# The opening phase of the first half, rewritten as one routine with explicit program order on three engines

A Trainium2 kernel in Tile, reviewed for correctness before it was run.

## The reference

~~~python
import jax, jax.numpy as jnp
from jax import lax
import numpy as np
D_MODEL = 1024
BATCH = 1
SEQ = 1024
DEPTH = 1
DEC_BATCH = 8
DEC_SEQ = 4
PAST_LEN = 8192
PAGE_SIZE = 128
LRU_BW = 128
D_RNN = (4 * D_MODEL // 3) // LRU_BW * LRU_BW
LRU_BLOCKS = D_RNN // LRU_BW
CONV_W = 4
LRU_C = 8.0
GLA_HEADS = 4
GLA_DK_TOTAL = D_MODEL // 2
GLA_DV_TOTAL = D_MODEL
GLA_DK = GLA_DK_TOTAL // GLA_HEADS
GLA_DV = GLA_DV_TOTAL // GLA_HEADS
GLA_RANK = 16
GLA_TAU = 16.0
GLA_CHUNK = 16
D_FF = ((8 * D_MODEL // 3 + 255) // 256) * 256
EPS = 1e-6
IN_SIZES = (D_RNN, D_RNN, GLA_DK_TOTAL, GLA_DK_TOTAL, GLA_DV_TOTAL, GLA_DV_TOTAL, GLA_RANK, D_MODEL, D_MODEL)
N_IN = sum(IN_SIZES)
kernel_name = "hybrid_rglru_gla_adaln_decode_step"
def _rmsnorm(x, g):
    xf = x.astype(jnp.float32)
    return xf * lax.rsqrt(jnp.mean(xf * xf, axis=-1, keepdims=True) + EPS) * g.astype(jnp.float32)
def _lin_combine(e1, e2):
    a1, b1 = e1
    a2, b2 = e2
    return a1 * a2, a2 * b1 + b2
def _causal_conv(u, buf, w, b):
    xa = jnp.concatenate([buf.astype(jnp.float32), u], axis=1)
    T = u.shape[1]
    out = b.astype(jnp.float32)
    for i in range(CONV_W):
        out = out + xa[:, i:i + T] * w[i].astype(jnp.float32)
    return out, xa[:, -(CONV_W - 1):]
def _rg_lru(xc, h0, wa, ba, wx, bx, lam):
    B, T, _ = xc.shape
    xb = xc.reshape(B, T, LRU_BLOCKS, LRU_BW)
    r = jax.nn.sigmoid(jnp.einsum('btnw,nwv->btnv', xb, wa.astype(jnp.float32)).reshape(B, T, D_RNN) + ba)
    i = jax.nn.sigmoid(jnp.einsum('btnw,nwv->btnv', xb, wx.astype(jnp.float32)).reshape(B, T, D_RNN) + bx)
    log_a = -LRU_C * jax.nn.softplus(-lam.astype(jnp.float32)) * r
    a = jnp.exp(log_a)
    b = jnp.sqrt(-jnp.expm1(2.0 * log_a)) * (i * xc)
    b = b.at[:, 0].add(a[:, 0] * h0.astype(jnp.float32))
    _, h = lax.associative_scan(_lin_combine, (a, b), axis=1)
    return h, h[:, -1]
def _gla_chunked(q, k, v, g, S0):
    B, T, H, K = q.shape
    V = v.shape[-1]
    C = min(GLA_CHUNK, T)
    n = -(-T // C)
    pad = n * C - T
    def blocks(z):
        z = jnp.pad(z, ((0, 0), (0, pad), (0, 0), (0, 0)))
        return z.reshape(B, n, C, H, z.shape[-1]).transpose(1, 0, 3, 2, 4)
    mask = jnp.tril(jnp.ones((C, C), dtype=bool))[:, :, None]
    def step(S, inp):
        qc, kc, vc, gc = inp
        bc = jnp.cumsum(gc, axis=2)
        decay = jnp.exp(jnp.where(mask, bc[:, :, :, None, :] - bc[:, :, None, :, :], -jnp.inf))
        att = jnp.einsum('bhik,bhjk,bhijk->bhij', qc, kc, decay)
        o = jnp.einsum('bhij,bhjv->bhiv', att, vc) + jnp.einsum('bhik,bhkv->bhiv', qc * jnp.exp(bc), S)
        b_last = bc[:, :, -1:, :]
        S = jnp.exp(b_last[:, :, 0, :])[..., None] * S + jnp.einsum('bhjk,bhjv->bhkv', kc * jnp.exp(b_last - bc), vc)
        return S, o
    S_T, o = lax.scan(step, S0.astype(jnp.float32), (blocks(q), blocks(k), blocks(v), blocks(g)))
    o = o.transpose(1, 0, 3, 2, 4).reshape(B, n * C, H, V)[:, :T]
    return o, S_T
def _layer(x, c, conv_buf, h0, S0, norm1_g, norm2_g, ada_w, ada_b, w_in, conv_w, conv_b,
           lru_wa, lru_ba, lru_wx, lru_bx, lru_lambda, gla_wa2, gla_ba, gla_norm_g,
           proj_a, proj_b, w_out, ffn_w1, ffn_w2):
    B, T, _ = x.shape
    mod = jax.nn.silu(c.astype(jnp.float32)) @ ada_w + ada_b
    sh1, sc1, gt1, sh2, sc2, gt2 = jnp.split(mod[:, None, :], 6, axis=-1)
    h = _rmsnorm(x, norm1_g) * (1.0 + sc1) + sh1
    u = h @ w_in
    idx = [int(s) for s in np.cumsum(IN_SIZES)[:-1]]
    u_x, u_g, u_q, u_k, u_v, u_r, u_lr, u_ga, u_gb = jnp.split(u, idx, axis=-1)
    xc, new_conv = _causal_conv(u_x, conv_buf, conv_w, conv_b)
    h_lru, h_T = _rg_lru(xc, h0, lru_wa, lru_ba, lru_wx, lru_bx, lru_lambda)
    y_a = h_lru * jax.nn.gelu(u_g)
    q = u_q.reshape(B, T, GLA_HEADS, GLA_DK) * (GLA_DK ** -0.5)
    k = u_k.reshape(B, T, GLA_HEADS, GLA_DK)
    v = u_v.reshape(B, T, GLA_HEADS, GLA_DV)
    g = (jax.nn.log_sigmoid(u_lr @ gla_wa2 + gla_ba) / GLA_TAU).reshape(B, T, GLA_HEADS, GLA_DK)
    o, S_T = _gla_chunked(q, k, v, g, S0)
    o = o * lax.rsqrt(jnp.mean(o * o, axis=-1, keepdims=True) + EPS) * gla_norm_g.reshape(GLA_HEADS, GLA_DV)
    y_b = o.reshape(B, T, GLA_DV_TOTAL) * jax.nn.silu(u_r)
    m = jax.nn.sigmoid(u_ga) * (y_a @ proj_a) + jax.nn.sigmoid(u_gb) * (y_b @ proj_b)
    x = (x + gt1 * (m @ w_out)).astype(x.dtype)
    h2 = _rmsnorm(x, norm2_g) * (1.0 + sc2) + sh2
    f1, f2 = jnp.split(h2 @ ffn_w1, 2, axis=-1)
    x = (x + gt2 * ((jax.nn.silu(f1) * f2) @ ffn_w2)).astype(x.dtype)
    return x, new_conv.astype(x.dtype), h_T.astype(x.dtype), S_T.astype(x.dtype)
def setup_inputs(seed: int = 0) -> dict:
    key = jax.random.key(seed)
    ks = jax.random.split(key, 32)
    nrm = jax.random.normal
    D = D_MODEL
    u = jax.random.uniform(ks[20], (DEPTH, D_RNN), minval=0.9, maxval=0.999)
    s = u ** (1.0 / LRU_C)
    lru_lambda = jnp.log(s) - jnp.log1p(-s)
    return {
        "x_prompt": nrm(ks[0], (BATCH, SEQ, D)),
        "x_sample": nrm(ks[1], (DEC_BATCH, DEC_SEQ, D)),
        "c_prompt": nrm(ks[2], (BATCH, D)),
        "c_sample": nrm(ks[3], (DEC_BATCH, D)),
        "state_conv": nrm(ks[4], (DEPTH, DEC_BATCH, CONV_W - 1, D_RNN)) * 0.5,
        "state_lru": nrm(ks[5], (DEPTH, DEC_BATCH, D_RNN)) * 0.5,
        "state_gla": nrm(ks[6], (DEPTH, DEC_BATCH, GLA_HEADS, GLA_DK, GLA_DV)) * 0.3,
        "norm1_g": 1.0 + 0.05 * nrm(ks[7], (DEPTH, D)),
        "norm2_g": 1.0 + 0.05 * nrm(ks[8], (DEPTH, D)),
        "ada_w": nrm(ks[9], (DEPTH, D, 6 * D)) * (0.3 * D ** -0.5),
        "ada_b": 0.05 * nrm(ks[10], (DEPTH, 6 * D)),
        "w_in": nrm(ks[11], (DEPTH, D, N_IN)) * D ** -0.5,
        "conv_w": nrm(ks[12], (DEPTH, CONV_W, D_RNN)) * CONV_W ** -0.5,
        "conv_b": 0.02 * nrm(ks[13], (DEPTH, D_RNN)),
        "lru_wa": nrm(ks[14], (DEPTH, LRU_BLOCKS, LRU_BW, LRU_BW)) * LRU_BW ** -0.5,
        "lru_ba": 0.02 * nrm(ks[15], (DEPTH, D_RNN)),
        "lru_wx": nrm(ks[16], (DEPTH, LRU_BLOCKS, LRU_BW, LRU_BW)) * LRU_BW ** -0.5,
        "lru_bx": 0.02 * nrm(ks[17], (DEPTH, D_RNN)),
        "lru_lambda": lru_lambda,
        "gla_wa2": nrm(ks[18], (DEPTH, GLA_RANK, GLA_DK_TOTAL)) * GLA_RANK ** -0.5,
        "gla_ba": 1.0 + 0.1 * nrm(ks[19], (DEPTH, GLA_DK_TOTAL)),
        "gla_norm_g": 1.0 + 0.05 * nrm(ks[21], (DEPTH, GLA_DV_TOTAL)),
        "proj_a": nrm(ks[22], (DEPTH, D_RNN, D)) * D_RNN ** -0.5,
        "proj_b": nrm(ks[23], (DEPTH, GLA_DV_TOTAL, D)) * GLA_DV_TOTAL ** -0.5,
        "w_out": nrm(ks[24], (DEPTH, D, D)) * D ** -0.5,
        "ffn_w1": nrm(ks[25], (DEPTH, D, 2 * D_FF)) * D ** -0.5,
        "ffn_w2": nrm(ks[26], (DEPTH, D_FF, D)) * D_FF ** -0.5,
        "final_g": 1.0 + 0.05 * nrm(ks[27], (D,)),
    }
def reference(x_prompt, x_sample, c_prompt, c_sample, state_conv, state_lru, state_gla,
              norm1_g, norm2_g, ada_w, ada_b, w_in, conv_w, conv_b, lru_wa, lru_ba, lru_wx, lru_bx,
              lru_lambda, gla_wa2, gla_ba, gla_norm_g, proj_a, proj_b, w_out, ffn_w1, ffn_w2, final_g):
    Bp = x_prompt.shape[0]
    dt = x_prompt.dtype
    xp, xs = x_prompt, x_sample
    conv_p, lru_p, gla_p, conv_s, lru_s, gla_s = [], [], [], [], [], []
    for l in range(DEPTH):
        p = (norm1_g[l], norm2_g[l], ada_w[l], ada_b[l], w_in[l], conv_w[l], conv_b[l],
             lru_wa[l], lru_ba[l], lru_wx[l], lru_bx[l], lru_lambda[l], gla_wa2[l], gla_ba[l],
             gla_norm_g[l], proj_a[l], proj_b[l], w_out[l], ffn_w1[l], ffn_w2[l])
        xp, cb, hT, ST = _layer(xp, c_prompt,
                                jnp.zeros((Bp, CONV_W - 1, D_RNN), dt),
                                jnp.zeros((Bp, D_RNN), dt),
                                jnp.zeros((Bp, GLA_HEADS, GLA_DK, GLA_DV), dt), *p)
        conv_p.append(cb); lru_p.append(hT); gla_p.append(ST)
        xs, cb, hT, ST = _layer(xs, c_sample, state_conv[l], state_lru[l], state_gla[l], *p)
        conv_s.append(cb); lru_s.append(hT); gla_s.append(ST)
    y_prompt = _rmsnorm(xp, final_g).astype(x_prompt.dtype)
    y_sample = _rmsnorm(xs, final_g).astype(x_sample.dtype)
    return (y_prompt, y_sample, jnp.stack(conv_p), jnp.stack(lru_p), jnp.stack(gla_p),
            jnp.stack(conv_s), jnp.stack(lru_s), jnp.stack(gla_s))
_drawn_inputs = setup_inputs
def setup_inputs(seed=0):
    import zlib
    import numpy as np
    out = dict(_drawn_inputs(seed))
    spreads = {}
    factors = {'norm2_g': 6.706, 'lru_ba': 8.0, 'lru_bx': 7.561, 'gla_norm_g': 8.0}
    for name, (base, spread) in spreads.items():
        noise = np.random.default_rng([zlib.crc32(name.encode()), seed]).standard_normal(out[name].shape)
        drawn = base * np.exp(spread * noise) if base else spread * noise
        out[name] = __import__('jax').numpy.asarray(drawn.astype(out[name].dtype))
    for name, factor in factors.items():
        out[name] = (out[name] * factor).astype(out[name].dtype)
    return out
~~~

## The kernel before

This version passed the check below.

Parts that the change does not touch are left out, as marked.

~~~python
from contextlib import ExitStack
import concourse.bass as bass
import concourse.tile as tile
from concourse import mybir
from concourse._compat import with_exitstack
F32 = mybir.dt.float32
F32R = mybir.dt.float32r
I32 = mybir.dt.int32
AF = mybir.ActivationFunctionType
OP = mybir.AluOpType
AX = mybir.AxisListType
PSUM = bass.MemoryType.PSUM
P = 128
D = 1024
KD = 8
NR = 10
NH = 4
NF = 22
NB = 8
TS = 4
HP = 512
NS = NB * TS
WID = (HP, HP + NS)
CHUNKS = ([(0, HP)], [(0, 272), (272, 272)])
LEVELS = (64, 32, 16, 8, 4, 2, 1)
EPS = 1e-6
EARLY = 4
AHEAD = 70
def starts_of(w):
    return [min(i, w - P) for i in range(0, w, P)]
GSPLIT = (6, 5)
V_N1, V_N2, V_ADAB, V_CW, V_CB = 0, 8, 16, 64, 104
V_BA, V_BX, V_LAM, V_GBA, V_GN, V_FG = 114, 124, 134, 144, 148, 156
V_TOT = 164
T_UX, T_UG, T_Q, T_K, T_V, T_R, T_GA, T_GB = 0, 10, 20, 24, 28, 36, 44, 52
def bc(ap, shape):
    return ap.to_broadcast(shape)
@with_exitstack
def hybrid_layer(ctx, tc, I, O):
    nc = tc.nc
    pe, act, dve, pool, sp = nc.tensor, nc.scalar, nc.vector, nc.gpsimd, nc.sync
    held_order = [True]
    def keep(ins):
        if held_order[0]:
            tc.keep_in_program_order(ins)
    cp = ctx.enter_context(tc.tile_pool(name="cp", bufs=1))
    wp = ctx.enter_context(tc.tile_pool(name="wp", bufs=3))
    hp = ctx.enter_context(tc.tile_pool(name="hp", bufs=8))
    sbig = ctx.enter_context(tc.tile_pool(name="sbig", bufs=17))
    xp = ctx.enter_context(tc.tile_pool(name="xp", bufs=8))
    tp = ctx.enter_context(tc.tile_pool(name="tp", bufs=6))
    axp = ctx.enter_context(tc.tile_pool(name="axp", bufs=2, space=PSUM))
    def S(name, dt=F32):
        return sbig.tile([P, 2 * 544], dt, tag="S", name=name)
    def T(name, w=544):
        return tp.tile([P, w], F32, tag="t", name=name)
    def ACC(name):
        return tp.tile([P, 544], F32, tag="acc", name="acc" + name, bufs=2)
    mmp = ExitStack()
    mmk = [0, None]
    def mm_pool(banks):
        mmp.close()
        mmk[:] = banks, mmp.enter_context(tc.tile_pool(name=f"mm{banks}", bufs=6 // banks, space=PSUM))
    def mm(name):
        return mmk[1].tile([P, mmk[0], 512], F32, tag="mm", name=name)
    def ax(name):
        return axp.tile([P, 512], F32, tag="ax", name=name)
    ct = cp.tile([P, KD, 9], F32, name="ct")
    sp.dma_start(ct, I["cT"])
    vec = cp.tile([P, V_TOT], F32, name="vec")
    sp.dma_start(vec, I["vec"])
    ident = cp.tile([P, P], F32, name="ident")
    pool.dma_start(ident, I["ident"])
    lmask = cp.tile([P, 7, 64], F32, name="lmask")
    bmask = cp.tile([P, NB], F32, name="bmask")
    hlru0 = cp.tile([P, NR, NB], F32, name="hlru0")
    sconv = cp.tile([P, NR, NB, 3], F32, name="sconv")
    def load_later():
        for t, src in (lmask, "lmask"), (bmask, "bmask"), (hlru0, "slru"), (sconv, "sconv"):
            sp.dma_start(t, I[src])
    wa2 = cp.tile([P, NH, P], F32R, name="wa2")
    ones = cp.tile([P, 1], F32, name="ones")
    pool.memset(ones, 1.0)
    rmask = cp.tile([P, 544], F32, name="rmask")
    pool.memset(rmask, 1.0)
    pool.memset(rmask[:, 0:HP:P], 0.0)
    pool.memset(rmask[:, HP:544:TS], 0.0)
    hist = cp.tile([P, NR, 3], F32, name="hist")
    pool.memset(hist, 0.0)
    hlast = cp.tile([P, NR], F32, name="hlast")
    sfin = cp.tile([P, NH, 256], F32, name="sfin")
    tails = cp.tile([P, NR, 36], F32, name="tails")
    mod = cp.tile([P, 48, 9], F32, name="mod")
    gains = cp.tile([P, 4, KD, 9], F32, name="gains")
    shd = cp.tile([P, 2, KD, NB], F32, name="shd")
    def load_raw(src, n, name):
        raw = wp.tile([P, 1024], F32, tag="raw", name=name + "_raw")
        sp.dma_start(raw[:, :n], src)
        return raw
    def load_w(src, n, name):
        return split_w(load_raw(src, n, name), n, name)
    def split_w(raw, n, name):
        hl = wp.tile([P, 2, 1024], F32R, tag="hl", name=name + "_hl", bufs=3)
        with tc.high_priority(AHEAD):
            act.activation(hl[:, 0, :n], raw[:, :n], AF.Copy)
            dve.tensor_sub(hl[:, 1, :n], raw[:, :n], hl[:, 0, :n].bitcast(F32))
        return hl
    held = {}
    def load_kept(key, src, n, name, last):
        if key in held:
            return held.pop(key)
        hl = load_w(src, n, name)
        if last:
            held[key] = hl
        return hl
    def split_apart(raw, n, name):
        hi, lo = S(name + "_hi", F32R), S(name + "_lo", F32R)
        act.activation(hi[:, :n], raw, AF.Copy)
        dve.tensor_sub(lo[:, :n], raw, hi[:, :n].bitcast(F32))
        return Apart(hi, lo)
    class Apart:
# ... lines 122 to 126 left out
    def w_in_tile(t, name):
        return load_w(I["w_in"][t], 1024, name)
    def split(dst, src, n):
        act.activation(dst[:, 0:n], src, AF.Copy)
        dve.tensor_sub(dst[:, n:2 * n], src, dst[:, 0:n].bitcast(F32))
    cth = cp.tile([P, KD, 32], F32, name="cth")
    dve.memset(cth, 0.0)
    act.activation(cth[:, :, 0:9], ct, AF.Tanh, scale=0.5)
    dve.scalar_tensor_tensor(cth[:, :, 0:9], cth[:, :, 0:9], 1.0, ct, op0=OP.add, op1=OP.mult)
    def groups(t, n):
        return t.rearrange("p (j g m) -> p j m g", g=4, m=32)[:, :, 0:n, :]
    def ada_load(cc, k):
        raw = S(f"ada{cc}{k}")
        sp.dma_start(raw[:, :1024], I["ada_w"][cc, k])
        return raw
    def ada_loads(cc):
        return [ada_load(cc, k) for k in range(4)]
    def ada_chunk(cc, raws=None):
        ps = ax(f"adaps{cc}")
        for k in range(4):
            raw = raws[k] if raws else ada_load(cc, k)
            c = 256 * (k // 2)
            for g in range(4):
                keep(pe.matmul(ps[32 * g:32 * g + 32, c:c + 256], cth[:, 4 * (k % 2) + g, :], raw[:, g * 256:(g + 1) * 256],
                          start=(k % 2 == 0), stop=(k % 2 == 1), skip_group_check=True))
            yield 0.5
        yield 0.0
        row = T(f"adar{cc}")
        act.activation(row[:, :512], ps, AF.Copy)
        tps = ax(f"adat{cc}")
        for i in range(4):
            keep(pe.transpose(tps[:, i * P:(i + 1) * P], row[:, i * P:(i + 1) * P], ident))
        mo = mod[:, 4 * cc:4 * cc + 4, :]
        dve.tensor_reduce(mo, groups(tps, 9), axis=AX.X, op=OP.add)
        dve.scalar_tensor_tensor(mo, mo, 0.5, bc(vec[:, V_ADAB + 4 * cc:V_ADAB + 4 * cc + 4].unsqueeze(2), [P, 4, 9]),
                                 op0=OP.mult, op1=OP.add)
        ada_derive(cc, mo)
        yield 0.5
    def ada_derive(cc, mo):
        ch, j = cc // 2, 4 * (cc % 2)
        if ch in (1, 4):
            g0 = (V_N1 if ch == 1 else V_N2) + j
            dve.scalar_tensor_tensor(gains[:, ch // 4, j:j + 4, :], mo, 1.0, bc(vec[:, g0:g0 + 4].unsqueeze(2), [P, 4, 9]),
                                     op0=OP.add, op1=OP.mult)
        if ch in (0, 3):
            sl = shd[:, ch // 3, j:j + 4, :]
            dve.tensor_sub(sl, mo[:, :, 1:9], bc(mo[:, :, 0:1], [P, 4, NB]))
        if ch in (2, 5):
            dve.tensor_scalar_mul(gains[:, 2 if ch == 2 else 3, j:j + 4, :], mo, 0.5)
    def ada_rest():
        for cc in range(4, 12):
            yield from ada_chunk(cc)
    vh = cp.tile([P, 28], F32, name="vh")
    lw = cp.tile([P, 6, NR], F32, name="lw")
    sp4 = cp.tile([P, NR], F32, name="sp4")
    def derive():
        wraw = S("wa2raw")
        w3 = wraw[:, :NH * P].rearrange("p (h m) -> p h m", m=P)
        pool.dma_start(w3, I["wa2"])
        act.activation(wa2, w3, AF.Copy)
        dve.tensor_sub(wa2[96:112], w3[96:112], wa2[96:112].bitcast(F32))
        dve.tensor_scalar_mul(vh[:, 0:20], vec[:, V_BA:V_BA + 20], 0.5)
# ... lines 189 to 201 left out
        dve.tensor_scalar(lw[:, 4], lam, -1.0, 0.0, op0=OP.mult, op1=OP.max)
        dve.scalar_tensor_tensor(lw[:, 5], lw[:, 3], 2.0, lw[:, 4], op0=OP.mult, op1=OP.add)
        dve.tensor_scalar_mul(sp4, lw[:, 5], -4.0)
    def rsqrt(dst, ssq, n, scale, name):
        w = cp.tile([P, 3, 16], F32, name="rs_" + name, tag="rs", bufs=2)
        a, t = w[:, 0, :n], w[:, 1, :n]
        yi = cp.tile([P, 16], I32, name="ri_" + name, tag="ri", bufs=2)
        dve.tensor_scalar(a, ssq, scale, EPS, op0=OP.mult, op1=OP.add)
        dve.tensor_scalar(yi[:, :n], a.bitcast(I32), -0.5, float(0x5F3759DF), op0=OP.mult, op1=OP.add)
        y = yi[:, :n].bitcast(F32)
        for it in range(3):
            dve.scalar_tensor_tensor(t, a, -0.5, y, op0=OP.mult, op1=OP.mult)
            dve.tensor_mul(t, t, y)
            o = dst if it == 2 else w[:, 2, :n]
            dve.scalar_tensor_tensor(o, t, 1.5, y, op0=OP.add, op1=OP.mult)
            y = o
    def drain(g):
        for _ in g:
            pass
# ... lines 221 to 223 left out
    def weave(g, extra, n):
        for w in g:
            yield w + sum(next(extra, 0.0) for _ in range(n))
    def side(g, extra):
        for w in g:
            next(extra, None)
            yield w
        yield from extra
    def mix(main, fill):
        credit = 0.0
        for want in main:
            credit = min(credit, 3.0) - want
            while credit < 0:
                got = next(fill, None)
                if got is None:
                    break
                credit += got
    class Half:
        def __init__(s, hf):
            s.hf, s.N = hf, WID[hf]
            s.n = "ab"[hf]
            s.whole = (0, s.N, None, None)
            s.parts = [(0, 256, 0, 0), (256, 256, 0, 256)] if hf == 0 else [(0, 272, 0, 0), (272, 272, 1, 0)]
            s.adas = ada_rest() if hf == 0 else iter(())
            s.early = {}
            s.lr_raw = None
        def ada(s, n):
            return sum(next(s.adas, 0.0) for _ in range(n))
        def pv(s, ps):
            return ps[:, 0, :] if s.hf == 0 else ps[:, :, :272]
# ... lines 254 to 259 left out
        def gemm(s, ps, hl, nk, rhs, k0=0, first=True, last=True, part=None, hk=0):
            N = s.N
            if part is None:
                pieces = [(0, HP, 0, 0)] if s.hf == 0 else s.parts
            else:
                pieces = [part]
            for kt in range(nk):
                x = rhs[k0 + kt]
                wh = hl[:, 0, (hk + kt) * P:(hk + kt + 1) * P]
                wl = hl[:, 1, (hk + kt) * P:(hk + kt + 1) * P]
                st, en = first and kt == 0, last and kt == nk - 1
                for o, w, bank, off in pieces:
                    out = ps[:, bank, off:off + w]
                    keep(pe.matmul(out, wh, x[:, o:o + w], start=st, stop=False))
                    keep(pe.matmul(out, wh, x[:, N + o:N + o + w], start=False, stop=False))
                    keep(pe.matmul(out, wl, x[:, o:o + w], start=False, stop=en))
        def ssq_mm(s, ps, src, starts, col0, first, last):
            for i, o in enumerate(starts):
                keep(pe.matmul(ps[:, col0 + i:col0 + i + 1], src[:, o:o + P], ones,
                          start=(first and i == 0), stop=(last and i == len(starts) - 1), skip_group_check=True))
        def spread(s, rstd, w, name):
            starts = starts_of(w)
            nt = len(starts)
            rps = [ax("rps" + name)] + ([ax("rpt" + name)] if w > HP else [])
            done = 0
            for i, st in enumerate(starts):
                n = st + P - done
                o = rps[0][:, done:done + n] if done < HP else rps[1][:, :n]
                keep(pe.matmul(o, bc(rstd[:, i:i + 1], [P, P]), ident[:, P - n:], start=True, stop=True))
                done += n
            rb = T("rb" + name)
            act.activation(rb[:, :min(w, HP)], rps[0][:, :min(w, HP)], AF.Copy)
            if w > HP:
                act.activation(rb[:, HP:w], rps[1][:, :w - HP], AF.Copy)
            return rb
        def add_sq(s, acc, x, w, i, name, apart=False):
            if i == 0:
                act.activation(acc[0][:, :w], x, AF.Square)
                return
            sq = T("sq" + name)
            act.activation(sq[:, :w], x, AF.Square)
            if i < KD - 1 or not apart:
                dve.tensor_add(acc[0][:, :w], acc[0][:, :w], sq[:, :w])
            else:
                acc.append(sq)
        def norm(s, acc, w, box, name):
            starts = starts_of(w)
            nt = len(starts)
            ps = ax("nps" + name)
            for i, a in enumerate(acc):
                s.ssq_mm(ps, a, starts, 0, i == 0, i == len(acc) - 1)
            rstd = cp.tile([P, 5], F32, name="rstd" + name, tag="rstd", bufs=2)
            rsqrt(rstd[:, :nt], ps[:, :nt], nt, 1.0 / D, name)
            yield 5
            box.append(s.spread(rstd[:, :nt], w, name))
            yield 1.5
        def modulate(s, hs, xs, rb, part, kts, gslot, sh0, name):
            N = s.N
            o, w = part[0], part[1]
            for kt in kts:
                xn = T(f"xn{name}{kt}")
                g0, b0 = gains[:, gslot, kt, 0:1], mod[:, sh0 + kt, 0:1]
                if o + w > HP:
                    e = HP - o
                    sv = lambda t: t.rearrange("p (b t) -> p b t", t=TS)
                    xv = sv(xs[kt][:, e:w])
                    fx = cp.tile([P, NB, TS], F32, tag="fx", name=f"fm{name}{kt}", bufs=2)
                    dve.tensor_mul(fx, xv, sv(rb[:, e:w]))
                    dve.tensor_mul(fx, fx, bc(gains[:, gslot, kt, 1:9].unsqueeze(2), [P, NB, TS]))
                dve.scalar_tensor_tensor(xn[:, :w], xs[kt], g0, rb[:, :w], op0=OP.mult, op1=OP.mult)
                if o + w > HP:
                    dve.tensor_add(sv(xn[:, e:w]), fx, bc(shd[:, gslot, kt, :].unsqueeze(2), [P, NB, TS]))
                if len(hs) <= kt:
                    hs.append(hp.tile([P, 2 * 544], F32R, tag="h", name=f"h{name}{kt}"))
                h = hs[kt]
                act.activation(h[:, o:o + w], xn[:, :w], AF.Identity, bias=b0)
                dve.scalar_tensor_tensor(h[:, N + o:N + o + w], xn[:, :w], b0, h[:, o:o + w].bitcast(F32),
                                         op0=OP.add, op1=OP.subtract)
                yield 0.0
        def load_x(s):
            N = s.N
            s.xs = []
            s.acc = [ACC("1" + s.n)]
            for i in range(4):
                xt = S(f"x{s.n}{i}")
                sp.dma_start(xt[:, :2 * N], I["x" + s.n][:, i * 2 * N:(i + 1) * 2 * N])
                s.xs += [xt[:, :N], xt[:, N:2 * N]]
            for kt in range(KD):
                s.add_sq(s.acc, s.xs[kt], N, kt, f"1{s.n}{kt}", s.hf == 0)
        def norm1_sum(s):
            s.rb1 = []
            yield from s.norm(s.acc, s.N, s.rb1, "1" + s.n)
        def norm1(s):
            box = s.rb1
            s.h = []
            for q in range(2):
                if s.hf == 0 and q:
                    raws = [load_raw(I["w_in"][t], 1024, f"early{t}") for t in (T_Q, T_Q + 1)]
                    a3, a1 = ada_loads(3), ada_loads(1)
                    raws += [load_raw(I["w_in"][t], 1024, f"early{t}") for t in (T_K, T_K + 1)]
                    s.lr_half(0)
                    for i, t in enumerate((T_Q, T_Q + 1, T_K, T_K + 1)):
                        hl = (split_w if i < 3 else split_apart)(raws[i], 1024, f"early{t}")
                        ps = mm(f"early{t}")
                        s.gemm(ps, hl, 4, s.h, 0, True, False)
                        s.early[t] = ps, hl
                        if i == 1:
                            c3, c1 = ada_chunk(3, a3), ada_chunk(1, a1)
                            for g in c3, c1:
                                for _ in range(4):
                                    next(g)
                            drain(c3)
                            drain(c1)
                yield from s.modulate(s.h, s.xs, box[0], s.whole, range(4 * q, 4 * q + 4), 0, 0, "1" + s.n)
        def lr_half(s, q):
            n = s.n
            if q == 0:
                raw = s.lr_raw or load_raw(I["w_lr"], 1024, "lr" + n)
                hl = S("lr_hl" + n, F32R)
                w = s.lr_w = hl[:, :1024].rearrange("p (k m) -> p k m", m=P)
                r3 = raw.rearrange("p (k m) -> p k m", m=P)
                act.activation(hl[:, :1024], raw, AF.Copy)
                dve.tensor_sub(w[:, :, 32:48], r3[:, :, 32:48], w[:, :, 32:48].bitcast(F32))
                s.lr_ps = mm("lrps" + n)
            ps, w = s.lr_ps, s.lr_w
            for kt in range(4 * q, 4 * q + 4):
                for ci, (o, wd) in enumerate(CHUNKS[s.hf]):
                    keep(pe.matmul(ps[:, ci, :wd], w[:, kt, :], s.h[kt][:, o:o + wd], start=(kt == 0), stop=False))
                    keep(pe.matmul(ps[:, ci, :wd], w[:, kt, :], s.h[kt][:, s.N + o:s.N + o + wd], start=False, stop=(kt == KD - 1)))
        def lr(s):
            n = s.n
            if s.hf:
                s.lr_half(0)
            s.lr_half(1)
            ps = s.lr_ps
            yield 3.5
            s.lrt = tp.tile([P, 544], F32R, tag="acc", name="lrt" + n, bufs=2)
            act.activation(s.sv(s.lrt[:, :s.N]), s.pv(ps), AF.Copy)
            lo = s.sv(s.lrt[64:80, :s.N])
            dve.tensor_sub(lo, s.pv(ps)[64:80], lo.bitcast(F32))
        def proj_h(s, t, name):
            if t in s.early:
                ps, hl = s.early.pop(t)
                s.gemm(ps, hl, 4, s.h, 4, False, True, hk=4)
                return ps
            ps = mm(name)
            s.gemm(ps, w_in_tile(t, name), KD, s.h)
            return ps
        def qk(s, pr, box):
            n, N = f"{s.n}{pr}", s.N
            z, q, k = S("z" + n), S("q" + n), S("k" + n)
            for i in range(2):
                ps = s.proj_h(T_Q + 2 * pr + i, f"qps{n}{i}")
                act.activation(s.sv(q[:, i * N:(i + 1) * N]), s.pv(ps), AF.Copy, scale=float(128 ** -0.5))
                yield 5.2
            for i in range(2):
                h = 2 * pr + i
                ps = mm(f"zps{n}{i}")
                for ci, (o, w) in enumerate(CHUNKS[s.hf]):
                    pe.matmul(ps[:, ci, :w], wa2[:, h, :], s.lrt[:, o:o + w], start=True, stop=True)
                act.activation(s.sv(z[:, i * N:(i + 1) * N]), s.pv(ps), AF.Identity, bias=vec[:, V_GBA + h:V_GBA + h + 1])
            yield 1.8
            for i in range(2):
                ps = s.proj_h(T_K + 2 * pr + i, f"kps{n}{i}")
                act.activation(s.sv(k[:, i * N:(i + 1) * N]), s.pv(ps), AF.Copy)
                yield 5.2
            box += [z, q, k]
        def values(s, pr, vts):
            n, N = f"{s.n}{pr}", s.N
            if s.hf and pr == 0:
                s.vsall, s.vsplit = S("vs"), S("vr", F32R)
            pend = None
            def tp_(i, c, vt, vs, vf):
                tps = ax(f"vtp{n}{i}{c}")
                for t in range(4):
                    pe.transpose(tps[:, t * P:(t + 1) * P], vf[:, t * P:(t + 1) * P], ident)
                act.activation(vt[:, :1024].rearrange("p (t v) -> p t v", t=4)[:, :, c * P:(c + 1) * P],
                               tps.rearrange("p (t v) -> p t v", t=4), AF.Copy)
                if s.hf:
                    t2 = ax(f"vtq{n}{i}{c}")
                    pe.transpose(t2[:NS, :P], vf[:, HP:], ident)
                    dve.tensor_copy(vs[0][:, c * P:(c + 1) * P], t2[:NS, :P])
                    vr = tp.tile([P, 4, NS], F32R, tag="vr", name=f"vr{n}{i}{c}", bufs=2)
                    dve.tensor_copy(vr[:, 0:3:2, :], bc(vf[:, HP:].unsqueeze(1), [P, 2, NS]))
                    dve.tensor_sub(vr[:, 1:4:2, :], bc(vf[:, HP:].unsqueeze(1), [P, 2, NS]), vr[:, 0:3:2, :].bitcast(F32))
                    t3 = ax(f"vtr{n}{i}{c}")
                    pe.transpose(t3[:, :P], vr.rearrange("p a b -> p (a b)").bitcast(F32), ident)
                    act.activation(vs[1][:, c * P:(c + 1) * P], t3[:, :P], AF.Copy)
            for i in range(2):
                vt = S(f"v{n}{i}")
                vs = None
                vts.append(vt)
                if s.hf:
                    hc = slice((2 * pr + i) * 256, (2 * pr + i + 1) * 256)
                    vs = (s.vsall[:NS, hc], s.vsplit[:, hc])
                    vts.append(vs)
                for c in range(2):
                    ps = s.proj_h(T_V + 4 * pr + 2 * i + c, f"vps{n}{i}{c}")
                    vf = T(f"vf{n}{i}{c}")
                    act.activation(s.sv(vf[:, :N]), s.pv(ps), AF.Copy)
                    if pend:
                        tp_(*pend)
# ... lines 462 to 464 left out
        def gla(s, pr, z, q, k, vg, vts):
# ... lines 466 to 471 left out
            act.activation(e, e, AF.Exp)
            act.activation(e, e, AF.Ln, bias=1.0)
            dve.scalar_tensor_tensor(z, z, 0.0, e, op0=OP.min, op1=OP.subtract)
            bct = S("bc" + n)
            b_ = bct[:, :W2]
            for i in range(2):
                dve.tensor_tensor_scan(b_[:, i * N:(i + 1) * N], rmask[:, :N], z[:, i * N:(i + 1) * N], 0.0,
                                       op0=OP.mult, op1=OP.add)
            yield 3
            e0t, qet, ket = S("e0" + n), S("qe" + n), S("ke" + n)
# ... lines 482 to 502 left out
            if s.hf:
                atts = tp.tile([NS, 64], F32, tag="atts", name="atts" + n, bufs=2)
# ... lines 505 to 548 left out
            def lev_d(li, sps, s2):
                b = LEVELS[li]
                def put(dst, src, nq, nt, w):
                    dst = dst[:nq].rearrange("p (t s two b) -> p t s two b", t=nt, two=2, b=b)[:, :, :, 1, :]
                    msk = bc(lmask[:nq, li, :w].bitcast(I32).unsqueeze(1), [nq, nt, w])
# ... lines 554 to 578 left out
            for i in range(2):
# ... lines 580 to 583 left out
                for t in range(4):
# ... lines 585 to 596 left out
                    else:
                        st = tp.tile([P, 256], F32, tag="st", name=f"st{n}{i}{t}", bufs=2)
# ... lines 599 to 612 left out
                if s.hf:
                    pool.dma_start(O["gla_p"][:, h, :], st_prev)
                    vs = vts[2 * i + 1]
                    kr = tp.tile([P, 4, NS], F32R, tag="vr", name=f"kr{n}{i}", bufs=2)
# ... lines 617 to 669 left out
        def head_norm(s, pr):
# ... lines 671 to 677 left out
            rstd = cp.tile([P, 10], F32, name="orstd" + n, tag="orstd", bufs=2)
# ... lines 679 to 685 left out
        def r_tiles(s):
            N = s.N
            s.sr = []
            for j in range(8):
                ps = s.proj_h(T_R + j, f"rps{s.n}{j}")
                tr = xp.tile([P, 544], F32, tag="X", name=f"sr{s.n}{j}")
# ... lines 692 to 695 left out
        def y_b_tiles(s):
            N = s.N
# ... lines 698 to 705 left out
        def lru_x(s, nb):
# ... lines 707 to 725 left out
            L = HP if s.hf == 0 else 568
# ... lines 727 to 753 left out
        def lru_g(s, nb, beta, a, ti):
# ... lines 755 to 762 left out
            if s.hf:
                a0, b0 = a[:, HP:544:TS], ti[:, HP:544:TS]
                t8 = cp.tile([P, NB], F32, tag="t8", name="t8" + n, bufs=2)
# ... lines 766 to 779 left out
        def lru(s):
            N = s.N
            xs, ms, gs = {}, {}, {}
            def gate(nb):
                if nb % 2 == 0:
                    ms[nb // 2] = tp.tile([P, 2 * 544], F32, tag="m2t", name=f"lm{s.n}{nb}", bufs=1)
# ... lines 786 to 811 left out
        def merge_b(s):
            N = s.N
            s.mb = []
            for j in range(KD):
# ... lines 816 to 822 left out
                m = xp.tile([P, 544], F32, tag="X", name="mb" + n)
# ... lines 824 to 842 left out
        def residual(s, dst, ps, slot, j, src, part, name):
# ... lines 844 to 848 left out
            if smp and part[2] is not None:
                e = HP - o
                dve.scalar_tensor_tensor(d[:, :e], pv[:, :e], gains[:, slot, j, 0:1], src[:, :e], op0=OP.mult, op1=OP.add)
                fx = cp.tile([P, NB, TS], F32, tag="fx", name="fx" + name, bufs=2)
# ... lines 853 to 856 left out
            if smp:
                fx = cp.tile([P, NB, TS], F32, tag="fx", name="fx" + name, bufs=2)
# ... lines 859 to 864 left out
        def out_proj(s, part, acc):
            o, w = part[0], part[1]
            for q in range(KD):
# ... lines 868 to 873 left out
                if o == 0:
                    s.x.append(xp.tile([P, 544], F32, tag="X", name="xm" + n))
# ... lines 876 to 906 left out
        def ffn1_first(s, part, n):
            for f in range(n) if part[0] == 0 else range(n - 1, -1, -1):
                if part[0] == 0:
                    s.act.append(S(f"fa{s.n}{f}", F32R))
                yield from s.pair(f, part, s.act[f])
        def ffn1(s, g, f0=0):
            if f0 == 0:
                s.act = []
            for f in range(11 * g + f0, 11 * g + 11):
                a = S(f"fa{s.n}{f}", F32R)
                yield from s.pair(f, s.whole, a)
                s.act.append(a)
        def ffn2(s, g, part, acc=None):
            o, w = part[0], part[1]
            back = part[2] is not None and o > 0
            fr = part[2] is not None and o == 0
            for q in range(KD):
                j = KD - 1 - q if back else q
                n = f"{s.n}{g}{o}{j}"
                ps = mm("f3ps" + n)
                for pi in (1, 0) if back else (0, 1):
                    nk, k0 = GSPLIT[pi], pi * GSPLIT[0]
                    hl = load_kept(("f3", j, pi), I["ffn2"][2 * j + g][:, k0 * P:(k0 + nk) * P], nk * P, f"f3{n}{pi}",
                                   fr and (j == KD - 1 or (j == KD - 2 and pi == 1)))
                    s.gemm(ps, hl, nk, s.act, k0, pi == int(back), pi != int(back), part=None if part[2] is None else part)
                s.residual(s.x[j], ps, 3, j, s.x[j][:, s.cols(part)], part, "f" + n)
                if acc is not None:
                    s.add_sq(acc, s.x[j][:, s.cols(part)], w, q, "3" + n, back)
                yield w * 33 / 2400.0
        def finish(s, part, acc, queues=(pool,)):
            o, w = part[0], part[1]
            box = []
            yield from s.norm(acc, w, box, f"3{s.n}{o}")
            out = O["y" + s.n].rearrange("p (k n) -> p k n", k=KD)
            for j in range(0, KD, 2):
                y = S(f"y{s.n}{o}{j}")
                y2 = y[:, :2 * w].rearrange("p (k n) -> p k n", k=2)
                for i in range(2):
                    dve.scalar_tensor_tensor(y2[:, i], s.x[j + i][:, o:o + w], vec[:, V_FG + j + i:V_FG + j + i + 1], box[0][:, :w],
                                             op0=OP.mult, op1=OP.mult)
                    yield 0.0
                (queues[j // 2 % len(queues)]).dma_start(out[:, j:j + 2, o:o + w], y2)
        def back(s):
            s.x, s.h2 = [], []
            p0, p1 = s.parts
            a0, a1 = [ACC("20" + s.n)], [ACC("21" + s.n)]
            drain(s.out_proj(p0, a0))
            o1 = s.out_proj(p1, a1)
            next(o1)
            next(o1)
            mix(s.norm2(p0, a0), o1)
            drain(o1)
            s.act = []
            f = s.ffn1_first(p0, EARLY)
            next(f)
            next(f)
            mix(s.norm2(p1, a1), f)
            drain(f)
            drain(s.ffn1_first(p1, EARLY))
            drain(s.ffn1(0, EARLY))
            drain(s.ffn2(0, s.whole))
        def branches(s, before):
            s.y_a, s.os_ = [None] * NR, []
            b0, b1, v0, v1 = [], [], [], []
            head = chain(s.lr(), s.qk(0, b0))
            if before is not None:
                mix(before, head)
            drain(head)
            g0, g1 = s.values(0, v0), weave(s.values(1, v1), s.adas, 1)
            f = weave(s.qk(1, b1), s.adas, 1)
            r = weave(s.r_tiles(), s.adas, 2)
            l = s.lru()
            fill = chain(g0, f, g1, r, l)
            mix(s.gla(0, *b0, g0, v0), fill)
            drain(f)
            mix(side(s.gla(1, *b1, g1, v1), s.head_norm(0)), fill)
            mix(chain(iter([6]), s.head_norm(1)), fill)
            drain(r)
            s.y_b_tiles()
            for w in s.merge_b():
                next(l, None)
                next(l, None)
                s.ada(1)
            drain(l)
            drain(s.adas)
            if s.hf:
                pool.dma_start(O["tails"], tails)
            s.merge_a()
            s.back()
    A, B = Half(0), Half(1)
    mm_pool(1)
    idle = mm("idle")[:, 0]
    def occupy(src, n):
        for _ in range(n):
            keep(pe.matmul(idle, src[:, :P], src[:, :512], start=True, stop=True, skip_group_check=True))
    occupy(rmask, 5)
    A.load_x()
    a2, a0 = ada_loads(2), ada_loads(0)
    A.lr_raw = S("lr_raw")[:, :1024]
    sp.dma_start(A.lr_raw, I["w_lr"])
    sums = A.norm1_sum()
    next(sums)
    c2, c0 = ada_chunk(2, a2), ada_chunk(0, a0)
    for _ in range(4):
        next(c2)
    drain(sums)
    drain(c2)
    for _ in range(4):
        next(c0)
    occupy(a0[3], 1)
    drain(c0)
    occupy(a0[3], 3)
    drain(A.norm1())
    held_order[0] = False
    load_later()
    derive()
    A.branches(None)
    up1 = A.ffn1(1)
    for _ in range(16):
        next(up1)
    B.load_x()
    drain(up1)
    acc = [ACC("3a")]
    dn = A.ffn2(1, A.whole, acc)
    next(dn)
    mix(chain(B.norm1_sum(), B.norm1()), dn)
    drain(dn)
    mm_pool(2)
    B.branches(A.finish(A.whole, acc))
    drain(B.ffn1(1))
    p0, p1 = B.parts
    a0, a1 = [ACC("30b")], [ACC("31b")]
    drain(B.ffn2(1, p0, a0))
    dn = B.ffn2(1, p1, a1)
    next(dn)
    mix(B.finish(p0, a0), dn)
    drain(dn)
    drain(B.finish(p1, a1, (sp, act)))
    mmp.close()
_OUTS = {
    "ya": (P, KD * WID[0]), "yb": (P, KD * WID[1]), "tails": (P, NR, 36),
    "gla_p": (P, NH, 256), "gla_s": (NH, P, NB * 256),
}
def _tiles(w):
    import numpy as np
    k, n = w.shape
    return np.ascontiguousarray(w.reshape(k // P, P, n // P, P).transpose(2, 1, 0, 3).reshape(n // P, P, k))
def _feat(x):
    import numpy as np
    t, f = x.shape
    return x.T.reshape(f // P, P, t).transpose(1, 0, 2)
def _pack(inp):
    import numpy as np
    f = {k: np.asarray(v) for k, v in inp.items()}
    c = np.ascontiguousarray
    a = {}
    xp, xs = f["x_prompt"][0], f["x_sample"].reshape(NS, D)
    a["xa"] = c(_feat(xp[:HP]).reshape(P, -1))
    a["xb"] = c(_feat(np.concatenate([xp[HP:], xs], 0)).reshape(P, -1))
    a["cT"] = c(_feat(np.concatenate([f["c_prompt"], f["c_sample"]], 0)))
    col = lambda v: v.reshape(-1, P).T
    a["vec"] = c(np.concatenate([
        col(f["norm1_g"]), col(f["norm2_g"]), col(f["ada_b"]), col(f["conv_w"]), col(f["conv_b"]),
        col(f["lru_ba"]), col(f["lru_bx"]), col(f["lru_lambda"]), col(f["gla_ba"]), col(f["gla_norm_g"]),
        col(f["final_g"])], axis=1))
    w = f["w_in"][0]
    o = np.cumsum([0, 1280, 1280, 512, 512, 1024, 1024, 16, 1024, 1024])
    a["w_in"] = _tiles(np.concatenate([w[:, :o[6]], w[:, o[7]:]], 1))
    wl = np.zeros((P, KD, P), np.float32)
    wl[:, :, 0:16] = w[:, o[6]:o[7]].reshape(KD, P, 16).transpose(1, 0, 2)
    for o in (32, 64, 96):
        wl[:, :, o:o + 16] = wl[:, :, 0:16]
    a["w_lr"] = wl.reshape(P, KD * P)
    wa2 = np.zeros((P, NH, P), np.float32)
    wa2[0:16] = f["gla_wa2"][0].reshape(16, NH, P)
# ... lines 1082 to 1086 left out
    pa = _tiles(f["proj_a"][0])
    a["proj_a"] = c(pa.reshape(KD, P, 2, 640).transpose(0, 2, 1, 3).reshape(2 * KD, P, 640))
    a["proj_b"] = _tiles(f["proj_b"][0])
    a["w_out"] = _tiles(f["w_out"][0])
    w1 = _tiles(f["ffn_w1"][0])
    a["ffn1"] = c(w1.reshape(2, NF, P, D).transpose(1, 0, 2, 3).reshape(2 * NF, P, D))
    w2 = _tiles(f["ffn_w2"][0])
    a["ffn2"] = c(w2.reshape(KD, P, 2, 11 * P).transpose(0, 2, 1, 3).reshape(2 * KD, P, 11 * P))
    a["sconv"] = c(f["state_conv"][0].transpose(2, 0, 1).reshape(NR, P, NB, 3).transpose(1, 0, 2, 3))
    a["slru"] = c(f["state_lru"][0].T.reshape(NR, P, NB).transpose(1, 0, 2))
    a["sgla"] = c(f["state_gla"][0].transpose(1, 2, 0, 3).reshape(NH, P, NB * 256))
    a["ident"] = np.eye(P, dtype=np.float32)
    jj = np.arange(P)[:, None]
    ii = np.arange(64)[None, :]
# ... lines 1101 to 1103 left out
def kernel(**inputs):
    import numpy as np
    import concourse.bacc as _bacc
    from concourse.bass_utils import run_bass_kernel_spmd as _run
    arrays = _pack(inputs)
    nc = _bacc.Bacc("TRN2", target_bir_lowering=False, num_devices=1)
    I = {k: nc.dram_tensor("in_" + k, v.shape, F32, kind="ExternalInput").ap() for k, v in arrays.items()}
    O = {k: nc.dram_tensor("out_" + k, s, F32, kind="ExternalOutput").ap() for k, s in _OUTS.items()}
# ... lines 1112 to 1129 left out
~~~

## The change

The start of the kernel, up to the first half's normalised input and four partly accumulated projections, moves into one routine, `A.begin()`. The adaLN chunk is broken into multiply, row-copy and transpose steps, so that each step can be placed where its engine would otherwise wait. The per-matmul ordering hook is replaced by `as_written`, which chains the traced TensorE, ScalarE and VectorE instructions of this phase in the order written. The arithmetic is meant to stay the same; only its order changes.

~~~diff
--- before.py
+++ after.py
@@ -38,12 +38,16 @@
 @with_exitstack
 def hybrid_layer(ctx, tc, I, O):
     nc = tc.nc
     pe, act, dve, pool, sp = nc.tensor, nc.scalar, nc.vector, nc.gpsimd, nc.sync
-    held_order = [True]
-    def keep(ins):
-        if held_order[0]:
-            tc.keep_in_program_order(ins)
+    def traced():
+        return nc.cur_bb.bb.instructions
+    def as_written(begin, engines):
+        order = mybir.DependencyInfo(mybir.DependencyClass.NoSync, mybir.DependencyReason.DATA)
+        for e in engines:
+            mine = [i for i in list(traced())[begin:] if i.engine == e]
+            for a, b in zip(mine, mine[1:]):
+                tc.add_manual_dep(b, a.name, order, reason="as written")
     cp = ctx.enter_context(tc.tile_pool(name="cp", bufs=1))
     wp = ctx.enter_context(tc.tile_pool(name="wp", bufs=3))
     hp = ctx.enter_context(tc.tile_pool(name="hp", bufs=8))
     sbig = ctx.enter_context(tc.tile_pool(name="sbig", bufs=17))
@@ -140,29 +144,39 @@
         sp.dma_start(raw[:, :1024], I["ada_w"][cc, k])
         return raw
     def ada_loads(cc):
         return [ada_load(cc, k) for k in range(4)]
-    def ada_chunk(cc, raws=None):
-        ps = ax(f"adaps{cc}")
-        for k in range(4):
-            raw = raws[k] if raws else ada_load(cc, k)
-            c = 256 * (k // 2)
-            for g in range(4):
-                keep(pe.matmul(ps[32 * g:32 * g + 32, c:c + 256], cth[:, 4 * (k % 2) + g, :], raw[:, g * 256:(g + 1) * 256],
-                          start=(k % 2 == 0), stop=(k % 2 == 1), skip_group_check=True))
-            yield 0.5
-        yield 0.0
+    def ada_mul(cc, ps, k, raw):
+        c = 256 * (k // 2)
+        for g in range(4):
+            pe.matmul(ps[32 * g:32 * g + 32, c:c + 256], cth[:, 4 * (k % 2) + g, :], raw[:, g * 256:(g + 1) * 256],
+                      start=(k % 2 == 0), stop=(k % 2 == 1), skip_group_check=True)
+    def ada_row(cc, ps):
         row = T(f"adar{cc}")
         act.activation(row[:, :512], ps, AF.Copy)
+        return row
+    def ada_turn(cc, row):
         tps = ax(f"adat{cc}")
         for i in range(4):
-            keep(pe.transpose(tps[:, i * P:(i + 1) * P], row[:, i * P:(i + 1) * P], ident))
+            pe.transpose(tps[:, i * P:(i + 1) * P], row[:, i * P:(i + 1) * P], ident)
         mo = mod[:, 4 * cc:4 * cc + 4, :]
         dve.tensor_reduce(mo, groups(tps, 9), axis=AX.X, op=OP.add)
         dve.scalar_tensor_tensor(mo, mo, 0.5, bc(vec[:, V_ADAB + 4 * cc:V_ADAB + 4 * cc + 4].unsqueeze(2), [P, 4, 9]),
                                  op0=OP.mult, op1=OP.add)
         ada_derive(cc, mo)
+    def ada_chunk(cc):
+        ps = ax(f"adaps{cc}")
+        for k in range(4):
+            ada_mul(cc, ps, k, ada_load(cc, k))
+            yield 0.5
+        yield 0.0
+        ada_turn(cc, ada_row(cc, ps))
         yield 0.5
+    def ada_all(cc, raws):
+        ps = ax(f"adaps{cc}")
+        for k in range(4):
+            ada_mul(cc, ps, k, raws[k])
+        return ps
     def ada_derive(cc, mo):
         ch, j = cc // 2, 4 * (cc % 2)
         if ch in (1, 4):
             g0 = (V_N1 if ch == 1 else V_N2) + j
@@ -269,24 +283,24 @@
                 wl = hl[:, 1, (hk + kt) * P:(hk + kt + 1) * P]
                 st, en = first and kt == 0, last and kt == nk - 1
                 for o, w, bank, off in pieces:
                     out = ps[:, bank, off:off + w]
-                    keep(pe.matmul(out, wh, x[:, o:o + w], start=st, stop=False))
-                    keep(pe.matmul(out, wh, x[:, N + o:N + o + w], start=False, stop=False))
-                    keep(pe.matmul(out, wl, x[:, o:o + w], start=False, stop=en))
+                    pe.matmul(out, wh, x[:, o:o + w], start=st, stop=False)
+                    pe.matmul(out, wh, x[:, N + o:N + o + w], start=False, stop=False)
+                    pe.matmul(out, wl, x[:, o:o + w], start=False, stop=en)
         def ssq_mm(s, ps, src, starts, col0, first, last):
             for i, o in enumerate(starts):
-                keep(pe.matmul(ps[:, col0 + i:col0 + i + 1], src[:, o:o + P], ones,
-                          start=(first and i == 0), stop=(last and i == len(starts) - 1), skip_group_check=True))
+                pe.matmul(ps[:, col0 + i:col0 + i + 1], src[:, o:o + P], ones,
+                          start=(first and i == 0), stop=(last and i == len(starts) - 1), skip_group_check=True)
         def spread(s, rstd, w, name):
             starts = starts_of(w)
             nt = len(starts)
             rps = [ax("rps" + name)] + ([ax("rpt" + name)] if w > HP else [])
             done = 0
             for i, st in enumerate(starts):
                 n = st + P - done
                 o = rps[0][:, done:done + n] if done < HP else rps[1][:, :n]
-                keep(pe.matmul(o, bc(rstd[:, i:i + 1], [P, P]), ident[:, P - n:], start=True, stop=True))
+                pe.matmul(o, bc(rstd[:, i:i + 1], [P, P]), ident[:, P - n:], start=True, stop=True)
                 done += n
             rb = T("rb" + name)
             act.activation(rb[:, :min(w, HP)], rps[0][:, :min(w, HP)], AF.Copy)
             if w > HP:
@@ -317,9 +331,9 @@
             N = s.N
             o, w = part[0], part[1]
             for kt in kts:
                 xn = T(f"xn{name}{kt}")
-                g0, b0 = gains[:, gslot, kt, 0:1], mod[:, sh0 + kt, 0:1]
+                g0 = gains[:, gslot, kt, 0:1]
                 if o + w > HP:
                     e = HP - o
                     sv = lambda t: t.rearrange("p (b t) -> p b t", t=TS)
                     xv = sv(xs[kt][:, e:w])
@@ -328,15 +342,20 @@
                     dve.tensor_mul(fx, fx, bc(gains[:, gslot, kt, 1:9].unsqueeze(2), [P, NB, TS]))
                 dve.scalar_tensor_tensor(xn[:, :w], xs[kt], g0, rb[:, :w], op0=OP.mult, op1=OP.mult)
                 if o + w > HP:
                     dve.tensor_add(sv(xn[:, e:w]), fx, bc(shd[:, gslot, kt, :].unsqueeze(2), [P, NB, TS]))
-                if len(hs) <= kt:
-                    hs.append(hp.tile([P, 2 * 544], F32R, tag="h", name=f"h{name}{kt}"))
-                h = hs[kt]
-                act.activation(h[:, o:o + w], xn[:, :w], AF.Identity, bias=b0)
-                dve.scalar_tensor_tensor(h[:, N + o:N + o + w], xn[:, :w], b0, h[:, o:o + w].bitcast(F32),
-                                         op0=OP.add, op1=OP.subtract)
+                s.shift(hs, xn, part, kt, sh0, name)
                 yield 0.0
+        def shift(s, hs, xn, part, kt, sh0, name):
+            N = s.N
+            o, w = part[0], part[1]
+            b0 = mod[:, sh0 + kt, 0:1]
+            if len(hs) <= kt:
+                hs.append(hp.tile([P, 2 * 544], F32R, tag="h", name=f"h{name}{kt}"))
+            h = hs[kt]
+            act.activation(h[:, o:o + w], xn[:, :w], AF.Identity, bias=b0)
+            dve.scalar_tensor_tensor(h[:, N + o:N + o + w], xn[:, :w], b0, h[:, o:o + w].bitcast(F32),
+                                     op0=OP.add, op1=OP.subtract)
         def load_x(s):
             N = s.N
             s.xs = []
             s.acc = [ACC("1" + s.n)]
@@ -352,46 +371,90 @@
         def norm1(s):
             box = s.rb1
             s.h = []
             for q in range(2):
-                if s.hf == 0 and q:
-                    raws = [load_raw(I["w_in"][t], 1024, f"early{t}") for t in (T_Q, T_Q + 1)]
-                    a3, a1 = ada_loads(3), ada_loads(1)
-                    raws += [load_raw(I["w_in"][t], 1024, f"early{t}") for t in (T_K, T_K + 1)]
-                    s.lr_half(0)
-                    for i, t in enumerate((T_Q, T_Q + 1, T_K, T_K + 1)):
-                        hl = (split_w if i < 3 else split_apart)(raws[i], 1024, f"early{t}")
-                        ps = mm(f"early{t}")
-                        s.gemm(ps, hl, 4, s.h, 0, True, False)
-                        s.early[t] = ps, hl
-                        if i == 1:
-                            c3, c1 = ada_chunk(3, a3), ada_chunk(1, a1)
-                            for g in c3, c1:
-                                for _ in range(4):
-                                    next(g)
-                            drain(c3)
-                            drain(c1)
                 yield from s.modulate(s.h, s.xs, box[0], s.whole, range(4 * q, 4 * q + 4), 0, 0, "1" + s.n)
-        def lr_half(s, q):
+        def scaled(s, kts):
+            xns = {}
+            for kt in kts:
+                xns[kt] = T(f"xn1{s.n}{kt}")
+                dve.scalar_tensor_tensor(xns[kt][:, :s.N], s.xs[kt], gains[:, 0, kt, 0:1], s.rb1[0][:, :s.N], op0=OP.mult, op1=OP.mult)
+            return xns
+        def begin(s):
+            begin = len(traced())
+            occupy(rmask, 8)
+            s.load_x()
+            a2, a0 = ada_loads(2), ada_loads(0)
+            s.lr_raw = S("lr_raw")[:, :1024]
+            sp.dma_start(s.lr_raw, I["w_lr"])
+            ts = (T_Q, T_Q + 1, T_K, T_K + 1)
+            raws = [load_raw(I["w_in"][t], 1024, f"early{t}") for t in ts[:2]]
+            a3, a1 = ada_loads(3), ada_loads(1)
+            raws += [load_raw(I["w_in"][t], 1024, f"early{t}") for t in ts[2:]]
+            sums = s.norm1_sum()
+            next(sums)
+            row = ada_row(2, ada_all(2, a2))
+            drain(sums)
+            ada_turn(2, row)
+            xns = s.scaled(range(4))
+            ps = ada_all(0, a0)
+            s.lr_weights()
+            row = ada_row(0, ps)
+            occupy(a0[3], 1)
+            ada_turn(0, row)
+            occupy(a0[3], 3)
+            s.h = []
+            hl, ps = [None] * 4, [mm(f"early{t}") for t in ts]
+            def weights(i):
+                hl[i] = (split_w if i < 3 else split_apart)(raws[i], 1024, f"early{ts[i]}")
+            def part(i, kt):
+                s.gemm(ps[i], hl[i], 1, s.h, kt, kt == 0, False, hk=kt)
+            for kt in range(4):
+                s.shift(s.h, xns[kt], s.whole, kt, 0, "1" + s.n)
+                if kt == 0:
+                    weights(0)
+                s.lr_part(kt)
+                part(0, kt)
+            weights(1)
+            for kt in range(4):
+                part(1, kt)
+            row3 = ada_row(3, ada_all(3, a3))
+            weights(2)
+            p1 = ada_all(1, a1)
+            ada_turn(3, row3)
+            row1 = ada_row(1, p1)
+            weights(3)
+            xns = s.scaled(range(4, 8))
+            for kt in range(4):
+                part(2, kt)
+                if kt == 1:
+                    ada_turn(1, row1)
+            for kt in range(4):
+                part(3, kt)
+            s.early = {t: (ps[i], hl[i]) for i, t in enumerate(ts)}
+            for kt in range(4, 8):
+                s.shift(s.h, xns[kt], s.whole, kt, 0, "1" + s.n)
+            as_written(begin, (mybir.EngineType.PE, mybir.EngineType.Activation, mybir.EngineType.DVE))
+        def lr_weights(s):
             n = s.n
-            if q == 0:
-                raw = s.lr_raw or load_raw(I["w_lr"], 1024, "lr" + n)
-                hl = S("lr_hl" + n, F32R)
-                w = s.lr_w = hl[:, :1024].rearrange("p (k m) -> p k m", m=P)
-                r3 = raw.rearrange("p (k m) -> p k m", m=P)
-                act.activation(hl[:, :1024], raw, AF.Copy)
-                dve.tensor_sub(w[:, :, 32:48], r3[:, :, 32:48], w[:, :, 32:48].bitcast(F32))
-                s.lr_ps = mm("lrps" + n)
+            raw = s.lr_raw if s.hf == 0 else load_raw(I["w_lr"], 1024, "lr" + n)
+            hl = S("lr_hl" + n, F32R)
+            w = s.lr_w = hl[:, :1024].rearrange("p (k m) -> p k m", m=P)
+            r3 = raw.rearrange("p (k m) -> p k m", m=P)
+            act.activation(hl[:, :1024], raw, AF.Copy)
+            dve.tensor_sub(w[:, :, 32:48], r3[:, :, 32:48], w[:, :, 32:48].bitcast(F32))
+            s.lr_ps = mm("lrps" + n)
+        def lr_part(s, kt):
             ps, w = s.lr_ps, s.lr_w
-            for kt in range(4 * q, 4 * q + 4):
-                for ci, (o, wd) in enumerate(CHUNKS[s.hf]):
-                    keep(pe.matmul(ps[:, ci, :wd], w[:, kt, :], s.h[kt][:, o:o + wd], start=(kt == 0), stop=False))
-                    keep(pe.matmul(ps[:, ci, :wd], w[:, kt, :], s.h[kt][:, s.N + o:s.N + o + wd], start=False, stop=(kt == KD - 1)))
+            for ci, (o, wd) in enumerate(CHUNKS[s.hf]):
+                pe.matmul(ps[:, ci, :wd], w[:, kt, :], s.h[kt][:, o:o + wd], start=(kt == 0), stop=False)
+                pe.matmul(ps[:, ci, :wd], w[:, kt, :], s.h[kt][:, s.N + o:s.N + o + wd], start=False, stop=(kt == KD - 1))
         def lr(s):
             n = s.n
             if s.hf:
-                s.lr_half(0)
-            s.lr_half(1)
+                s.lr_weights()
+            for kt in range(4 * (1 - s.hf), KD):
+                s.lr_part(kt)
             ps = s.lr_ps
             yield 3.5
             s.lrt = tp.tile([P, 544], F32R, tag="acc", name="lrt" + n, bufs=2)
             act.activation(s.sv(s.lrt[:, :s.N]), s.pv(ps), AF.Copy)
@@ -997,28 +1060,10 @@
     mm_pool(1)
     idle = mm("idle")[:, 0]
     def occupy(src, n):
         for _ in range(n):
-            keep(pe.matmul(idle, src[:, :P], src[:, :512], start=True, stop=True, skip_group_check=True))
-    occupy(rmask, 5)
-    A.load_x()
-    a2, a0 = ada_loads(2), ada_loads(0)
-    A.lr_raw = S("lr_raw")[:, :1024]
-    sp.dma_start(A.lr_raw, I["w_lr"])
-    sums = A.norm1_sum()
-    next(sums)
-    c2, c0 = ada_chunk(2, a2), ada_chunk(0, a0)
-    for _ in range(4):
-        next(c2)
-    drain(sums)
-    drain(c2)
-    for _ in range(4):
-        next(c0)
-    occupy(a0[3], 1)
-    drain(c0)
-    occupy(a0[3], 3)
-    drain(A.norm1())
-    held_order[0] = False
+            pe.matmul(idle, src[:, :P], src[:, :512], start=True, stop=True, skip_group_check=True)
+    A.begin()
     load_later()
     derive()
     A.branches(None)
     up1 = A.ffn1(1)
~~~

## The check

The check is the build for the chip, then a run in the instruction-level simulator with its race detector on. The run must end, and the outputs must be finite and agree with the reference within bounds. The ways it can end:

A. it passes
B. a data race: two accesses to the same memory (SBUF, PSUM or DRAM) that nothing orders, a PSUM bank conflict among them
C. a semaphore race: a wait that different increments can meet, or an increment or clear that is not ordered with a wait and can change what the wait sees
D. deadlock or hang: instructions wait on each other for ever, whether the build finds the cycle, the simulator stops, or the run times out
E. NaN or inf turns up in an output or on the way
F. wrong values: finite, but they differ from the reference by more than the check allows
G. a read of memory that was never written or still holds another tile's data, or an access out of bounds
H. the build refuses the kernel: no space, an operand or instruction that the hardware rules do not allow, or a check of the builder such as low-precision accumulation
I. the chip stops the program with an error

## The review, before the run

The main risk is a cycle. Three engines are now held to program order while tiles still wait for slots.

**Direction of the edges.** `tc.add_manual_dep(b, a.name, ...)` makes the later instruction point at the earlier one. This is the same direction as an edge drawn to an instruction from those issued after it. The slice `[begin:]` covers only this phase, and the chains run per engine, so no edge crosses engines.

**PSUM tag `ax`, 2 slots.** The first writes run nps, adaps2, rps, adat2, adaps0, adat0, adaps3, adaps1, adat3, adat1.
- rps takes nps's slot after `rsqrt`'s first read. adat2 takes adaps2's slot after row 2 is copied.
- adaps0 waits for `rb`, and adat0 waits for reduce 2.
- adaps3 waits for row 0, and adaps1 waits for reduce 0. adat3 waits for row 3, and adat1 waits for row 1.
- Every releasing instruction is earlier on its own engine than anything that needs the new tile.

**PSUM tag `mm`, 6 slots.** idle, lrps and four early tiles make exactly 6. None needs a release.

**Tag `t`, 6 slots.** This is the tightest count.
- sq7 reuses sq1's slot after the first add.
- At `ada_row(0, ps)` the live tiles are rb, xn0 to xn3 and row 0, which is 6. Row 2 is already free, because the gains read by `scaled` come after its transposes.
- At the second `scaled` the live tiles are rb, row 1 and xn4 to xn7, again 6. Row 3 is free because `ada_turn(3, row3)` precedes it, and xn0 to xn3 are free after their shifts.
- Row 1 is held until `ada_turn(1, row1)`. On TensorE that needs only `part(2, 0)` and `part(2, 1)`, not xn4 to xn7, so there is no circle.

**Tag `S`, 17 slots.** x (4), a2 (4), a0 (4), lr_raw (1) and a3 (4) fill it. a1 reuses a2's slots after `ada_all(2, a2)`. `lr_hl` is tile 22 and uses x0 or x1 after the first `scaled`, or a0[0..2] after `ada_all(0, a0)`; both are traced before `lr_weights`. The hi/lo pair follows with more slots free.

**Tags `raw`, `hl`, `h`.** The fourth raw load waits for `weights(0)`, which needs only loads issued before it. Three `hl` tiles fill 3 slots, and the fourth weight goes to `S` through `split_apart`. Eight `h` tiles fill 8 slots.

**Cross-engine waits.** Shift 0 needs `ada_turn(0)`, which needs row 0. Row 0 sits behind the `lr_hl` copy, which depends only on the load and the slot above. VectorE's lr subtraction before reduce 0 waits on that same copy. `weights(3)` before the second `scaled` waits on raw 3, freed by `weights(0)`. No cycle appears.

**Accumulation.** `part` calls `gemm` with `nk=1`, `k0=kt`, `hk=kt`, `first=(kt == 0)` and `last=False`. Start is therefore set only on the first matmul, and `proj_h` resumes with k = 4 to 7. Interleaving with `lr_part` is safe because the groups lie in different banks. The PSUM page of the Trainium skill limits a start's clearing to the bank and quadrants written.

**Values.** `scaled` followed by `shift` equals the old `modulate` for the first half, which has no sample columns. Gains 0–3 come from chunk 2 and 4–7 from chunk 3. Shifts 0–3 come from chunk 0 and 4–7 from chunk 1. Each chunk is traced before its use. The second half still runs its sample fix before `s.shift`. `lr` covers k = 4 to 7 for A and 0 to 7 for B after `lr_weights`.

**Names.** `occupy` is defined before `A.begin()` runs. The visible uses of `keep`, `held_order` and `lr_half` are gone. `idle` is never read.

**Least trusted place.** This is `as_written` itself. Many adjacent VectorE pairs, such as those in `rsqrt`, also have a true read-after-write. The Trainium skill's VectorE perf-modes page says same-engine order alone does not make that safe. The added `NoSync` edge must sit beside the tracked data edge and not replace it. Edges of this class are offered for instructions that may also depend on their target, so merging is the likely behaviour.

Chances: A 80, B 5, C 1, D 7, E 1, F 2, G 1, H 3, I 0.

Forecast: A

## The result

The version passed the check. It also gave the right result on a Trainium2 chip.

## Why

**No cycle: on the three pinned engines every wait points back in code order.** `as_written` lists the phase's instructions per engine and calls `tc.add_manual_dep(b, a.name, order, ...)`, so each later instruction depends on the one before it on that engine. Data edges also run from earlier to later code. A deadlock would therefore need a slot whose release is written after the first write that wants it. Two groups of loads on the SP queue, which is not pinned, do wait in that way: the a1 loads wait for `ada_all(2, a2)`, and the fourth raw load waits for `weights(0)`. `ada_all(2, a2)` needs neither group, and `weights(0)` does not need the fourth raw load, so neither wait closes a cycle. The counts show no such wait on the pinned engines.

- **Tag `t`, 6 slots.** When `ada_row(0, ps)` writes, the tag holds rb, xn0 to xn3 and the new row. Row 2 was released by the transposes of `ada_turn(2, row)`, written earlier. At `s.scaled(range(4, 8))` it holds rb, row 1 and xn4 to xn7. Row 3 was released by `ada_turn(3, row3)`, and xn0 to xn3 by the four earlier shifts.
- **Tag `ax`, 2 slots.** adat3 needs one of the two banks that adaps3 and adaps1 hold. The row 3 copy, which empties adaps3, is written before `p1 = ada_all(1, a1)`. adat1 can take adaps1's bank, since `row1 = ada_row(1, p1)` precedes `ada_turn(1, row1)`.
- **Tag `S`, 17 slots.** x, a2, a0, lr_raw and a3 fill all 17. The a1 loads wait for a2, whose readers are in `ada_all(2, a2)` and depend on none of those loads. `lr_hl` is the 22nd tile. By then a0[0] to a0[2] have had their last readers in `ada_all(0, a0)`, which is written before `s.lr_weights()`.
- **Tag `mm`, 6 slots.** idle, lrps and four early tiles need no release.

**Slips that would have broken it (not run).**

With five `t` slots, the row 0 copy would be the waiter, and rb and xn0 to xn3 the holders. The copy comes first in the code. xn0 is released only by the later `s.shift`, which reads the `mod` values that `ada_turn(0, row)` makes from row 0. That is a deadlock.

Swapping the arguments to `add_manual_dep(a, b.name, ...)` would set the chain against the true data edges and close a cycle.

**Values.** `scaled` and `shift` repeat the two halves of the old `modulate` for a half without sample columns. Gains 4 to 7 come from chunk 3, and `ada_turn(3, row3)` precedes the second `scaled`. Had it come after, the read would have met unwritten `gains`, which the simulator fills with NaN. Shifts 4 to 7 come from chunk 1, turned inside the `part(2, kt)` loop and before the last four shifts.

**Accumulation.** `part` passes `kt == 0` as `first` and False as `last`, so a group starts once and stays open until `proj_h` adds k = 4 to 7. On a chip, passing True on every step would have cleared the written bits each time and lost the earlier sums. `range(4 * (1 - s.hf), KD)` gives A the remaining four steps and B all eight. Starting B at 4 would have left its group without a start.

**What is not settled.** No run with a part left out is shown. The pass does not say which edges mattered, or whether the phase became faster. How a NoSync edge combines with a tracked data edge between the same two instructions is not printed. The simulator pass with the race detector on and the right result on the chip agree with the data edge being kept, but do not show the mechanism.

## On a chip

What matters on silicon is whether adjacent dependent VectorE operations, such as those in `rsqrt`, really wait for one another. The Trainium skill's page "VectorE: DVE Perf Modes" reports stale reads between such operations when no semaphore or other operation stands between them. This version gave the right result on the chip, but nothing shown says which waits were emitted.

## The review in hindsight

The forecast was right. The step that decided it was counting live tiles per tag at the tight moments, above all "the live tiles are rb, xn0 to xn3 and row 0, which is 6". It then named releases that free reused slots, such as those of row 2 and row 3.

One sentence is loosely put: "Every releasing instruction is earlier on its own engine than anything that needs the new tile." For adat3 the release is a ScalarE copy and the needing instruction is a TensorE transpose, so positions on one engine cannot be compared. For this tag the sound argument is that chain edges, data edges and slot releases all point backwards in one code order. It does not cover the a1 loads and the fourth raw load, whose releases are written later; those need the separate argument that the release does not depend on the waiting load.

The closing remark that "merging is the likely behaviour" of the NoSync edge was a guess, and was marked as the least trusted place. The review also passed over `tc.high_priority(AHEAD)` in `split_w`, which asks for early scheduling of operations that the chains hold in place. A priority is not a dependency, so it adds no edge to a cycle.

## What to carry to other kernels

When several engines are pinned to written order, check whether each slot release stands earlier in the code than the first write that needs the slot. Where it stands later, as for a load issued ahead on an unpinned queue, check that nothing the release depends on waits for that write. Count live tiles per tag at the fullest moments. Check that the manual edge points from the later instruction to the earlier one. When a loop is split into single accumulation steps, check that exactly one step starts the group and that the later caller resumes at the next index.
